# Transformer layer: latent and block attention, gated feed-forward, gated embedding

A Trainium2 kernel in Tile, and a series of changes to it. Each change is traced through the code, then its result is given.

The kernel walks a list of units; a unit is mostly a pair of 128-row weight tiles of one matrix product, and `group` ties the units that accumulate into the same PSUM banks. Weights arrive by DMA in the `raws` buffers, and `split_hi` and `split_lo` turn them into high and low F32R parts in ring places, which `three` multiplies in three matmuls. The gate and up groups after `g0` mix plain pairs (`product`) with pairs done by seven products (`seven`), whose results are combined in the tile `U`. Norms, rotations, transposes and attention heads run as generators that `step` advances as the units run. Tile's dependency tracking orders the engines, and slots of the `big` pool are reused by tag as earlier tiles end.

## The kernel

This version passes the check below. Parts that the changes do not touch are left out, as marked.

~~~python
from contextlib import ExitStack
import concourse.bass as bass
import concourse.tile as tile
from concourse import mybir
from concourse._compat import with_exitstack
F32 = mybir.dt.float32
F32R = mybir.dt.float32r
BF = mybir.dt.bfloat16
I32 = mybir.dt.int32
AF = mybir.ActivationFunctionType
ALU = mybir.AluOpType
AX = mybir.AxisListType
PSUM = bass.MemoryType.PSUM
SEQ, D = 256, 2048
NT = SEQ // 128
KD = D // 128
HM, HB = 8, 8
NOPE, ROPE, DH = 128, 64, 128
RANK, PLE, DFF = 512, 256, 5632
C_KV = HM * (NOPE + ROPE)
C_PE = C_KV + RANK
C_QB = C_PE + ROPE
C_KB = C_QB + HB * DH
C_VB = C_KB + HB * DH
EPS = 1e-6
NEG = -1e30
MAGIC = 12582912.0
TWO_PI = 6.283185307179586
@with_exitstack
def kernel_body(ctx, tc, x, p, positions, attn_norm, w_in, kv_norm, w_ukv, w_o, ffn_norm,
                             w_gate, w_up, w_down, ple_norm, w_ple_gate, w_ple_proj, final_norm,
                             inv_freq, out):
    nc = tc.nc
    ctx.enter_context(tc.manual_schedule())
    const = ctx.enter_context(tc.tile_pool(name="const", bufs=1))
    wpool = ctx.enter_context(tc.tile_pool(name="wpool", bufs=3))
    big = ctx.enter_context(tc.tile_pool(name="big", bufs=1))
    work = ctx.enter_context(tc.tile_pool(name="work", bufs=2))
    small = ctx.enter_context(tc.tile_pool(name="small", bufs=2))
    psum = ctx.enter_context(tc.tile_pool(name="psum", bufs=1, space=PSUM))
    bank = [psum.tile([128, 512], F32, name=f"bank{i}") for i in range(8)]
    B = {"acc": bank[0:4], "rot": bank[4:8], "next": 0}
    def obank():
        b = B["rot"][B["next"] % len(B["rot"])]
        B["next"] += 1
        return b
    def swap_banks():
        n, rot = B["next"] % len(B["rot"]), B["rot"]
        B["acc"], B["rot"], B["next"] = rot[n:] + rot[:n], B["acc"], 0
    aT = [big.tile([128, KD, SEQ], F32R, name=f"aT{i}") for i in range(2)]
    xt = big.tile([128, NT, D], F32, name="x", tag="xh")
    x_v = x.rearrange("b (t q) d -> q (b t) d", q=128)
    def load_x(dst, c0, c1):
        nc.sync.dma_start(dst[:, :, c0:c1], x_v[:, :, c0:c1])
    jp = const.tile([128, 128], I32, name="jp")
    nc.gpsimd.iota(jp, pattern=[[1, 128]], base=0, channel_multiplier=-1)
    tabs = big.tile([128, 1152], F32, name="tabs", tag="tabs")
    cos, sin = (tabs[:, i:i + 128].rearrange("q (t f) -> q t f", t=NT) for i in (0, 128))
# ... lines 59 to 61 left out
    posi = const.tile([128, NT], I32, name="posi")
    def load_small():
        nc.gpsimd.tensor_copy(inv[:, 0:1], xt[:, 0, 256:257])
        nc.gpsimd.dma_start(inv, bass.AP(tensor=inv_freq.tensor, offset=inv_freq.offset, ap=[[0, 128], [1, 64]]))
        nc.gpsimd.dma_start(posi, positions.rearrange("o (t q) -> q (o t)", q=128))
        for g, r0, n in ((kv_norm, 0, 4), (ffn_norm, 4, 16), (ple_norm, 20, 16)):
            nc.gpsimd.dma_start(growb[r0:r0 + n], g.rearrange("o (k q) -> (o k) q", q=128))
    warm = const.tile([128, 1], F32, name="warm0")
    nc.vector.memset(warm, 0.0)
    nc.scalar.copy(warm, warm)
    ident = const.tile([128, 128], F32, name="ident")
    nc.vector.tensor_scalar(ident, jp, 0.0, None, op0=ALU.is_equal)
# ... lines 74 to 76 left out
    gain = const.tile([128, 52], F32, name="gain")
    def gains(rows, c0):
        n = rows.shape[0]
        b = obank()
        nc.tensor.transpose(b[:, 0:n], rows, ident[:n, :n])
        nc.vector.tensor_copy(gain[:, c0:c0 + n], b[:, 0:n])
    zero = work.tile([128, 512], BF, name="junk", tag="junk")
    nc.vector.memset(zero, 0.0)
    def warm_up(n):
        wb = obank()
        for _ in range(n):
            nc.tensor.matmul(wb, zero[:, 0:128], zero, start=True, stop=True)
    warm_up(4)
    gains(growa, 0)
    G_ATT, G_KV, G_FFN, G_PLE = 0, 16, 20, 36
    def split_psum(hi, lo, ps, scale=None):
        if scale is None:
            nc.scalar.copy(hi, ps)
            nc.vector.tensor_tensor(lo, ps, hi.bitcast(F32), op=ALU.subtract)
        else:
            nc.scalar.mul(hi, ps, scale)
            nc.vector.scalar_tensor_tensor(lo, ps, scale, hi.bitcast(F32), op0=ALU.mult, op1=ALU.subtract)
    def act_transpose(src, k0, g0, dst, kd0=None, scaled=False, sums=None):
        kd0 = k0 if kd0 is None else kd0
        part = src[:, :, k0 * 128:k0 * 128 + 256]
# ... lines 102 to 125 left out
    def square_sum(src, acc):
        junk = work.tile([128, 512], BF, name="junk", tag="junk")
        nc.scalar.activation(junk[:, :src.shape[-1]], src, AF.Square, accum_out=acc)
    def make_rstd(ss, n, name):
        nt = ss.shape[1]
        v = small.tile([128, nt], F32, name="rs_v", tag="rs_v")
        nc.vector.tensor_reduce(v, ss, axis=AX.X, op=ALU.add)
        nc.vector.tensor_scalar(v, v, 1.0 / n, EPS, op0=ALU.mult, op1=ALU.add)
        s = small.tile([128, nt], F32, name="rs_s", tag="rs_s")
        nc.scalar.activation(s, v, AF.Sqrt)
        y = small.tile([128, nt], F32, name="rs_y", tag="rs_y")
        nc.vector.reciprocal(y, s)
        e = small.tile([128, nt], F32, name="rs_e", tag="rs_e")
# ... lines 139 to 141 left out
        r = const.tile([128, nt], F32, name=name)
# ... lines 143 to 145 left out
    class Unit:
        pass
    def group(name, srcs, ks, chunks, lhs, evac, pool=None, singles=0, per=2, sums=None, sevens=(), adding=(),
              order=None, swap=False, bank0=0, deep=False):
        pairs = [ks[i:i + 1] for i in range(singles)] + [ks[i:i + per] for i in range(singles, len(ks), per)]
        st = {"banks": None, "begun": set()}
        for i, pr in enumerate(pairs):
            u = Unit()
            u.name, u.srcs, u.ks, u.chunks, u.lhs, u.st = name, srcs, pr, chunks, lhs, st
            u.first, u.last, u.evac, u.pool = i == 0, i == len(pairs) - 1, evac, pool
            u.order = order or [(c, t) for c in range(len(chunks)) for t in range(NT)]
            u.idx, u.store, u.again = i, None, None
            u.strassen, u.sevens_first, u.sevens_end = i in sevens, i in sevens[:1], i in sevens[-1:]
            u.mixed, u.sums, u.swap, u.bank0, u.deep, u.adding = len(sevens) > 0, sums, swap, bank0, deep, i in adding
            units.append(u)
    raw = {}
    RING = 12
    raws = [wpool.tile([128, 2048], F32, name=f"raw{i}", tag=f"raw{i}", bufs=1) for i in range(3)]
    ring = [wpool.tile([128, RING * 512], F32R, name=f"ring{p}", tag=f"ring{p}", bufs=1) for p in "hl"]
    more = []
    asking = [-1]
    def load(i):
        if i >= len(units) or units[i].again or i in raw:
            return
        u = units[i]
        u.asked = asking[0]
        n = sum(c1 - c0 for _, c0, c1 in u.srcs)
        nk = len(u.ks)
        if u.raw >= len(raws):
            raws.append(big.tile([128, 2048], F32, name=f"raw{u.raw}", tag=f"f1{'hl'[u.raw - 3]}"))
        r = raws[u.raw][:, 0:nk * n].rearrange("q (k c) -> q k c", k=nk)
        o = 0
        for w, c0, c1 in u.srcs:
            k0 = u.ks[0]
            nc.sync.dma_start(r[:, :, o:o + c1 - c0],
                              w[k0 * 128:(k0 + nk) * 128, c0:c1].rearrange("(k q) c -> q k c", q=128))
            o += c1 - c0
        raw[i] = r
# ... lines 184 to 186 left out
    def plan(wide):
        last, at = {}, 0
        def job(i, kind, kks, places):
            nonlocal at
            u, jb = units[i], Job()
            jb.unit, jb.kind, jb.kks, jb.turn, jb.first = i, kind, kks, len(turns), None
            if u.store:
                jb.wait = len(turns) - 3
            else:
                top = RING + 4 if u.deep else RING
                while at >= top or (at < RING < at + places) or at + places > top:
                    at = 0 if at + 1 >= top else at + 1
                jb.first = at
                jb.wait = max(last.get(x, -1) for x in range(at, at + places))
                for x in range(at, at + places):
                    last[x] = len(turns)
                at += places
            jobs.append(jb)
            return jb
        order = [0, 1, 2]
        for i, u in enumerate(units):
            u.turns = []
            if u.again:
                continue
            if i == wide + 3:
                order = [3, 4] + order
            u.raw = order.pop(0)
            order.append(u.raw)
            nch, nk = len(u.chunks), len(u.ks)
            if u.strassen:
                todo = [[("11 22", (0,), 2)], [("21", (0,), 1)], [("t3 t1", (0,), 2)], [("t2 t4", (0,), 2)]]
            elif u.store or u.adding or not u.mixed:
                todo = [[("", tuple(range(nk)), nk * nch)]]
            else:
                todo = [[("", (kk,), nch)] for kk in range(nk)]
                if u.last:
                    todo = [[x for y in todo for x in y]]
            for t in todo:
                u.turns.append([job(i, *x) for x in t])
                turns.append(i)
    def parts_of(jb):
        u = units[jb.unit]
        if not hasattr(jb, "h"):
            c = sum(b - a for _, a, b in u.srcs)
            n = {"": c * len(jb.kks), "21": 512}.get(jb.kind, 1024)
            if jb.first is None:
                hl = [x.rearrange("q k c -> q (k c)") for x in parts_tile("wf", u.store, (len(jb.kks), c))]
            elif jb.first >= RING:
                if not more:
                    more.extend(big.tile([128, 2048], F32R, name=f"more{p}", tag=f"f2{p}") for p in "hl")
                o = (jb.first - RING) * 512
                hl = [x[:, o:o + n] for x in more]
            else:
                hl = [x[:, jb.first * 512:jb.first * 512 + n] for x in ring]
            jb.h, jb.l = hl
            for j, kk in enumerate(jb.kks if not jb.kind else ()):
                u.parts = getattr(u, "parts", {})
                u.parts[kk] = [x[:, j * c:j * c + c] for x in hl]
        return jb.h, jb.l
    def raw_of(jb):
        f = raw[jb.unit].rearrange("q k c -> q (k c)")
        c = f.shape[1] // len(units[jb.unit].ks)
        c0, c1 = {"11 22": (512, 1536), "21": (1536, 2048), "t3 t1": (0, 1024), "t2 t4": (1024, 2048),
                  "": (jb.kks[0] * c, (jb.kks[-1] + 1) * c)}[jb.kind]
        return f[:, c0:c1]
    def by_row_tile(n, *aps):
        return [x.rearrange("q (k c) -> q k c", k=n) for x in aps]
    def split_hi(jb, c0=0, c1=None, n=1):
        h, l, r = by_row_tile(n, *parts_of(jb), raw_of(jb))
        if units[jb.unit].adding:
            nc.scalar.mul(l, r, -1.0)
            nc.gpsimd.dma_start(l, r, accum_op=ALU.add)
        nc.scalar.copy(h[:, :, c0:c1], r[:, :, c0:c1])
    def split_lo(jb, c0=0, c1=None, n=1):
        if units[jb.unit].adding:
            return
        h, l, r = by_row_tile(n, *parts_of(jb), raw_of(jb))
        tt = nc.vector.tensor_tensor
        tt(l[:, :, c0:c1], r[:, :, c0:c1], h[:, :, c0:c1].bitcast(F32), op=ALU.subtract)
        if jb.kind in ("11 22", "21"):
# ... lines 267 to 272 left out
            else:
                tt(b21, b21, b22, op=ALU.subtract)
    def split(jb):
        split_hi(jb)
        split_lo(jb)
    def three(b, xs, h, l, start, stop):
        xh, xl = xs
        nc.tensor.matmul(b, xh, h, start=start, stop=False)
        nc.tensor.matmul(b, xl, h, start=False, stop=False)
        nc.tensor.matmul(b, xh, l, start=False, stop=stop)
    def take_banks(u):
        banks = u.st["banks"] = u.st["banks"] or {}
        for j, ct in enumerate(u.order):
            if ct not in banks:
                banks[ct] = B["acc"][(j + u.bank0) % 4] if u.pool is None else obank()
    def begins(u, key):
        new = key not in u.st["begun"]
        u.st["begun"].add(key)
        return new
    def product(u, kks):
        end = u.last and kks[-1] == len(u.ks) - 1
        take_banks(u)
        parts = u.parts if not u.again else units[u.again].parts
        for c, t in u.order:
            c0, c1 = u.chunks[c]
            b = u.st["banks"][c, t][:, 0:c1 - c0]
            for kk in kks:
                h, l = parts[kk]
                three(b, u.lhs(u.ks[kk], t), h[:, c0:c1], l[:, c0:c1], begins(u, (c, t)), end and kk == kks[-1])
            if end:
                if u.mixed and u.evac is not gate_add:
                    us = S["U"][:, t, c0:c1]
                    nc.vector.tensor_tensor(us, us, b, op=ALU.add)
                    u.evac(c, t, c0, c1, us)
                else:
                    u.evac(c, t, c0, c1, b)
        if end and u.mixed:
            B["acc"], B["rot"], B["next"] = u.st["free"], [u.st["banks"][ct] for ct in u.order], 0
        elif end and u.swap:
            swap_banks()
    def seven(u, turn):
        st = u.st
        if turn == 0 and u.sevens_first:
            take_banks(u)
            n = B["next"] % 4
            st["free"] = B["rot"][n:] + B["rot"][:n]
            B["rot"], B["next"] = [st["banks"][0, 1]] if u.first else [], 0
            st.update(zip(("m1", "m7", "m5", "m6"), st["free"]))
        h, l = u.turns[turn][0].h, u.turns[turn][0].l
        k = u.ks[0]
        a11, a12, a22 = u.lhs(k, 0), u.lhs(k + 1, 0), u.lhs(k + 1, 1)
        s1, s2, s3, s4 = (u.sums(k, j) for j in range(4))
        todo = ((("m1", a11), ("m3", s4)), (("m2", a12),), (("m7", s3), ("m5", s1)), (("m6", s2), ("m4", a22)))[turn]
        alone = {"m2": (1, 0), "m3": (0, 0), "m4": (1, 1)}
        for q, (m, xs) in enumerate(todo):
            b = st["banks"][alone[m]] if m in alone else st[m]
            three(b, xs, h[:, 512 * q:512 * q + 512], l[:, 512 * q:512 * q + 512], begins(u, alone.get(m, m)),
                  u.sevens_end and m not in alone)
        if turn == 3 and u.sevens_end:
            U = S["U"] = big.tile([128, NT, 1024], F32, name="U", tag="vb")
            c2, c1 = U[:, :, 0:512], U[:, :, 512:1024]
            tt = nc.vector.tensor_tensor
            nc.scalar.copy(c1[:, 0], st["m1"])
            tt(c2[:, 0], c1[:, 0], st["m6"], op=ALU.add)
            tt(c1[:, 1], c2[:, 0], st["m7"], op=ALU.add)
            tt(c2[:, 0], c2[:, 0], st["m5"], op=ALU.add)
            tt(c2[:, 1], c1[:, 1], st["m5"], op=ALU.add)
            B["rot"], B["next"] = st["free"], 0
    tasks, posts = [], []
    def add(gen, wait=0, front=False):
        tasks.insert(0 if front else len(tasks), [wait, gen])
    def step():
        for tk in list(tasks):
            if tk[0] > 0:
                tk[0] -= 1
                continue
            try:
                d = next(tk[1])
                tk[0] = (d or 1) - 1
            except StopIteration:
                tasks.remove(tk)
    def lhs_of(tiles):
        return lambda k, t: (tiles[0][:, k, t * 128:(t + 1) * 128], tiles[1][:, k, t * 128:(t + 1) * 128])
    def rotary_tables():
        pos = const.tile([128, NT], F32, name="pos")
        nc.gpsimd.tensor_copy(pos, posi)
        scr = work.tile([128, 4, NT, 64], F32, name="ra", tag="ra", bufs=1)
        ang, n, nh, pr = (scr[:, i] for i in range(4))
# ... lines 361 to 380 left out
        PI = 3.1415925
# ... lines 382 to 387 left out
    def rope(x1, x2, cs, sn, shape, o1=None, o2=None):
# ... lines 389 to 394 left out
        a = work.tile([128, 512], F32, name="ra", tag="ra", bufs=1)
# ... lines 396 to 406 left out
    att = big.tile([128, 3072], F32, name="att", tag="att")
    turn = {"P": 0, "pT": 0}
    rb_tile, kp_tile = att[:, 2304:2816], att[:, 2816:3072]
    def attention_tile(kind):
        n = turn[kind]
        turn[kind] += 1
        o = (n % 4) * 384 if kind == "P" else 1536 + (n % 2) * 384
        return att[:, o:o + 384]
    def scores(scale, qT, kT, qpe, pT):
# ... lines 416 to 422 left out
        P = attention_tile("P")
        nc.vector.scalar_tensor_tensor(P, s[:, 0:384], scale, mask, op0=ALU.mult, op1=ALU.add)
        nm = small.tile([128, 2], F32, name="nm", tag="nm")
        sm = small.tile([128, 2], F32, name="sm", tag="sm")
# ... lines 427 to 433 left out
        ri = small.tile([128, 2], F32, name="ri", tag="ri")
# ... lines 435 to 442 left out
    def values(v, pT, oT):
        o = obank()
        nc.tensor.matmul(o[:, 0:256], v(0), pT[:, 0:256], start=True, stop=False)
        nc.tensor.matmul(o[:, 128:256], v(1), pT[:, 256:384], start=False, stop=True)
        split_psum(oT[0], oT[1], o[:, 0:256])
# ... lines 448 to 451 left out
        def alloc():
            t.append(attention_tile("pT"))
            return t[0]
# ... lines 455 to 460 left out
    def head_moba(hh):
        def alloc():
            if "pTb" not in S:
                S["pTb"] = big.tile([128, 8, 384], F32, name="pTb", tag="xh")
            return S["pTb"][:, hh]
        yield from scores(DH ** -0.5, S["qk"][0][:, hh], S["qk"][1][:, hh], None, alloc)
        yield 1
        S["doneB"] += 1
    S = {"done": 0, "doneB": 0}
    ssx = const.tile([128, NT, 4], F32, name="ssx")
    ssc = const.tile([128, NT, 1], F32, name="ssc")
    def x_stats(j):
        for t in range(NT):
            square_sum(xt[:, t, j * 512:(j + 1) * 512], ssx[:, t, j:j + 1])
# ... lines 475 to 483 left out
                def rx():
                    S["rx"] = make_rstd(ssx, D, "rx")
# ... lines 486 to 488 left out
    def stage_tile(n):
        return big.tile([128, NT, n], F32, name="stage", tag="stage")
    def cs_b(tab, t, nh, half):
        src = tab[:, t, ::(64 // half)] if half != 64 else tab[:, t, :]
        return src[:, None, :].to_broadcast([128, nh, half])
    def after_ga():
        def g():
            st = S["ga"]
            S["qpT"] = big.tile([128, 2, 4, SEQ], F32, name="qpT", tag="f1l")
            ckt = big.tile([128, 2, 4, SEQ], F32R, name="ckvT", tag="f1h")
            ck = [ckt[:, 0], ckt[:, 1]]
            S["ckvT"] = ck
            for t in range(NT):
                square_sum(st[:, t, 0:512], ssc[:, t, 0:1])
            kp = kp_tile.rearrange("q (t a b) -> q t a b", t=NT, a=2)
            pe = st[:, :, 512:576]
            for i in range(2):
                rope(pe[:, :, 0:32], pe[:, :, 32:64], cos[:, :, ::2], sin[:, :, ::2], [128, NT, 32],
                     kp[:, :, i, 0:32], kp[:, :, i, 32:64])
            yield 1
            S["rc"] = make_rstd(ssc, RANK, "rc")
            act_transpose(st, 0, G_KV, ck)
            act_transpose(st, 2, G_KV, ck)
            yield 1
            b = obank()
            for t in range(NT):
                nc.tensor.transpose(b[:, t * 128:(t + 1) * 128], kp[:, t].rearrange("q a b -> q (a b)"), ident)
            nc.scalar.copy(kpeT, b[:, 0:256])
        add(g())
    def transpose_heads(src, col, n, dst):
        for i0 in range(0, n, 2):
            b = obank()
            for i in range(2):
                for t in range(NT):
                    nc.tensor.transpose(b[:, (2 * i + t) * 128:(2 * i + t + 1) * 128],
                                        src[:, t, col(i0 + i):col(i0 + i) + 128], ident)
            nc.scalar.copy(dst[:, i0:i0 + 2, :], b.rearrange("q (a s) -> q a s", a=2))
            yield 1
    def qk_tile():
        if "qk" not in S:
            S["qk"] = [big.tile([128, 8, SEQ], F32, name=f"qk{i}", tag=f"f2{'hl'[i]}") for i in range(2)]
        return S["qk"]
    def after_q_mla(half):
        def g():
            st = S["q"]
            qk = qk_tile()
            qpT = S["qpT"][:, half]
            qp = qpT[:, 0:2].rearrange("q i s -> q (i s)").rearrange("q (t h r) -> q t h r", t=NT, h=4)
            s4 = st.rearrange("q t (h r) -> q t h r", h=4)
            for t in range(NT):
                rope(s4[:, t, :, 128:160], s4[:, t, :, 160:192], cs_b(cos, t, 4, 32), cs_b(sin, t, 4, 32),
                     [128, 4, 32], qp[:, t, :, 0:32], qp[:, t, :, 32:64])
            yield 1
            yield from transpose_heads(st, lambda i: i * 192, 4, qk[0][:, 4 * half:4 * half + 4])
            b = obank()
            for j in range(2):
                for t in range(NT):
                    nc.tensor.transpose(b[:, (2 * j + t) * 128:(2 * j + t + 1) * 128],
                                        qp[:, t, 2 * j:2 * j + 2, :].rearrange("q a b -> q (a b)"), ident)
            for i in range(2):
                nc.gpsimd.memset(qpT[64 - 64 * i:128 - 64 * i, i::2], 0.0)
                nc.scalar.copy(qpT[64 * i:64 * i + 64, i::2], b[64 * i:64 * i + 64].rearrange("q (h s) -> q h s", h=2))
        add(g())
    def after_kv(half):
        def g():
            st = S["kv", half]
            qk = S["qk"]
            yield 1
            yield from transpose_heads(st, lambda i: i * 256, 4, qk[1][:, 4 * half:4 * half + 4])
            yield 1
            for i in range(4):
                add(head_mla(half, i), 0, True)
                yield 1
        add(g())
    def after_qk_moba(half):
        def g():
            st = S["qkb"]
            qk = S["qk"]
            s8 = st.rearrange("q t (h r) -> q t h r", r=128)
            for h0 in (0, 4):
                for t in range(NT):
                    sh = s8[:, t, h0:h0 + 4]
                    rope(sh[:, :, 0:64], sh[:, :, 64:128], cs_b(cos, t, 4, 64), cs_b(sin, t, 4, 64), [128, 4, 64])
                    yield 1
            yield 1
            while S["done"] < 4 + 4 * half:
                yield 1
            q = transpose_heads(st, lambda i: i * 128, 4, qk[0][:, 4 * half:4 * half + 4])
            k = transpose_heads(st, lambda i: 512 + i * 128, 4, qk[1][:, 4 * half:4 * half + 4])
            for _ in zip(q, k):
                yield 1
            while S["done"] < 8:
                yield 1
            for i in range(4):
                add(head_moba(4 * half + i), 0, True)
                if half == 0 or i != 1:
                    yield 1
        add(g())
    def parts_tile(name, slot, shape=(8, SEQ)):
        return [big.tile([128, *shape], F32R, name=name + s, tag=f"{slot}{s}") for s in "hl"]
    def after_v_moba():
        def g():
            S["oB"] = parts_tile("oB", "f1")
            v = S["vb"]
            for hh in range(8):
                while S["doneB"] <= hh:
                    yield 1
                values(lambda kt: v[:, kt, hh * 128:(hh + 1) * 128], S["pTb"][:, hh],
                       (S["oB"][0][:, hh, :], S["oB"][1][:, hh, :]))
                if hh % 2 == 1:
                    yield 1
            S["h"] = big.tile([128, NT, D], F32, name="h", tag="xh")
            for j in range(4):
                load_x(S["h"], j * 512, j * 512 + 512)
        add(g(), 1)
    def simple_evac(key, alloc, rstd, after, nb=4):
        left = {"n": nb}
        def f(c, t, c0, c1, b):
            if left["n"] == nb:
                S[key] = alloc()
            nc.scalar.mul(S[key][:, t, c0:c1], b, S[rstd][:, t:t + 1])
            left["n"] -= 1
            if left["n"] == 0:
                after()
        return f
# ... lines 614 to 617 left out
    def kv_alloc(half):
        if "uv" not in S:
            S["uv"] = big.tile([128, 2, NT, 1024], F32, name="uv", tag="xh")
        return S["uv"][:, half]
    def oM_alloc():
        S["oM"] = parts_tile("oM", "f0")
    oM_alloc()
    def ck_l(k, t):
        return lhs_of(S["ckvT"])(k, t)
    def ga_evac(c, t, c0, c1, b):
        if "ga" not in S:
            S["ga"] = stage_tile(576)
            S["vb"] = big.tile([128, NT, 1024], F32, name="vb", tag="vb")
        r = S["rx"][:, t:t + 1]
        if c == 0:
            nc.scalar.mul(S["ga"][:, t, 0:512], b, r)
        else:
            nc.scalar.mul(S["ga"][:, t, 512:576], b[:, 0:64], r)
            nc.scalar.mul(S["vb"][:, t, 0:384], b[:, 64:448], r)
            if t == 1:
                after_ga()
# ... lines 639 to 643 left out
    group("q1", [(wi, 768, 1536)], K16, [(0, 384), (384, 768)], a_l,
          simple_evac("q", lambda: stage_tile(768), "rx", lambda: after_q_mla(1)))
    group("u1", [(wu, 1024, 2048)], [0, 1, 2, 3], C2, ck_l,
          simple_evac(("kv", 1), lambda: kv_alloc(1), "rc", lambda: after_kv(1)))
    group("qk0", [(wi, C_QB, C_QB + 512), (wi, C_KB, C_KB + 512)], K16, C2, a_l,
          simple_evac("qkb", lambda: stage_tile(1024), "rx", lambda: after_qk_moba(0)))
    group("qk1", [(wi, C_QB + 512, C_KB), (wi, C_KB + 512, C_VB)], K16, C2, a_l,
          simple_evac("qkb", lambda: stage_tile(1024), "rx", lambda: after_qk_moba(1)))
    def v_evac(c, t, c0, c1, b):
        nc.scalar.mul(S["vb"][:, t, 384 + c0:384 + c1], b, S["rx"][:, t:t + 1])
        if (c, t) == (1, 1):
            after_v_moba()
    group("v", [(wi, C_VB + 384, C_VB + 1024)], K16, [(0, 320), (320, 640)], a_l, v_evac)
    def o_l(k, t):
        tl = S["oM"] if k < 8 else S["oB"]
        return lhs_of(tl)(k % 8, t)
    ssh = const.tile([128, NT, 4], F32, name="ssh")
    ssp = const.tile([128, NT, 4], F32, name="ssp")
    ssf = const.tile([128, NT, 5], F32, name="ssf")
    def add_evac(col0, ss, after):
        left = {"n": 4}
        def f(c, t, c0, c1, b):
            h = S["h"]
            hs = h[:, t, col0 + c0:col0 + c1]
            nc.vector.tensor_tensor(hs, hs, b, op=ALU.add)
            if ss is not None:
                q = (col0 + c0) // 512
                square_sum(hs, ss[:, t, q:q + 1])
            left["n"] -= 1
            if left["n"] == 0 and after is not None:
                after()
        return f
    def add_later(col0, after):
        left = {"n": 4}
        def f(c, t, c0, c1, b):
            if left["n"] == 4:
                S["copied"] = big.tile([128, NT, 1024], F32, name="copied", tag="vb")
            nc.scalar.copy(S["copied"][:, t, c0:c1], b)
            left["n"] -= 1
            if left["n"] == 0:
                nc.gpsimd.dma_start(S["h"][:, :, col0:col0 + 1024], S["copied"], accum_op=ALU.add)
                if after is not None:
                    after()
        return f
    def norm_half(k0, g0, ss=None, name=None):
        def after():
            def g():
                for k in range(k0, k0 + 8, 2):
                    act_transpose(S["h"], k, g0, aT)
                    if k == k0 and ss is not None:
                        S[name] = make_rstd(ss, D, name)
                    if k % 4 == 2:
                        yield 1
            add(g(), 1)
        return after
    SEVENS = 4
    def ffn_norm_half(k0):
        def after():
            def g():
                if k0 == 0:
                    S["nrm"] = stage_tile(1024).rearrange("q t (a b) -> q (t a) b", a=2).rearrange(
                        "q n (u v) -> q n u v", u=2)
                    S["sums"] = big.tile([128, 2, 4, 3, 128], F32R, name="sums", tag="att")
                    if SEVENS > 4:
                        S["sums4"] = big.tile([128, 2, SEVENS - 4, 3, 128], F32R, name="sums4", tag="tabs")
                    S["s4"] = big.tile([128, SEVENS, 128], F32, name="s4", tag="vb")
                    S["rs"] = make_rstd(ssh[:, :, 0:2], D // 2, "rs")
                    yield 1
                def scale(k):
                    for t in range(NT):
                        nc.scalar.mul(S["nrm"][:, (k // 2) % 2, t], S["h"][:, t, k * 128:k * 128 + 256], S["rs"][:, t:t + 1])
                scale(k0)
                if k0:
                    scale(k0 + 2)
                yield 1
                for k in range(k0, k0 + 8, 2):
                    sums = [*(sums_of(k, i) for i in range(2)), S["s4"][:, k // 2]] if k // 2 < SEVENS else None
                    act_transpose(S["h"], k, G_FFN, aT, scaled=True, sums=sums)
                    nx = k + (4 if k0 else 2)
                    if nx < k0 + 8:
                        scale(nx)
                    if k == 8:
                        rf = make_rstd(ssh, D, "rf0")
                        S["rf"] = const.tile([128, NT], F32, name="rf")
                        nc.vector.reciprocal(S["rf"], S["rs"])
                        nc.vector.tensor_tensor(S["rf"], S["rf"], rf, op=ALU.mult)
                    yield 1
            add(g(), 1 if k0 == 0 else 0)
        return after
    def sums_of(k, i):
        return S["sums"][:, i, k // 2] if k < 8 else S["sums4"][:, i, k // 2 - 4]
    def a_sums(k, j):
        if j == 3:
            return tuple(aT[i][:, k, 128:256] for i in range(2))
        return tuple(sums_of(k, i)[:, j] for i in range(2))
    def fourth_sums():
        split_psum(*(aT[i][:, 0:2 * SEVENS:2, 128:256] for i in range(2)), S["s4"])
    group("wo0", [(wo, 0, 1024)], K16, C2, o_l, add_evac(0, ssh, ffn_norm_half(0)))
    group("wo1", [(wo, 1024, 2048)], K16, C2, o_l, add_evac(1024, ssh, ffn_norm_half(8)), swap=True, deep=True)
    ffT = {}
    def gate_evac(c, t, c0, c1, b):
        if "ff" not in S:
            S["ff"] = stage_tile(1024)
        nc.scalar.activation(S["ff"][:, t, c0:c1], b, AF.Silu, scale=S["rf"][:, t:t + 1])
        if "s4" in S and (c, t) == (1, 1):
            fourth_sums()
            S.pop("s4")
    def gate_add(c, t, c0, c1, b):
        if "ff" not in S:
            S["ff"] = stage_tile(1024)
        nc.scalar.copy(S["ff"][:, t, c0:c1], b)
        if (c, t) == (0, 1):
            nc.gpsimd.dma_start(S["ff"], S["U"], accum_op=ALU.add)
            def silu():
                for i in range(NT):
                    nc.scalar.activation(S["ff"][:, i], S["ff"][:, i], AF.Silu, scale=S["rf"][:, i:i + 1])
                yield 1
            add(silu(), 4)
    def up_evac(ci, n, nb):
        left = {"n": nb}
        def f(c, t, c0, c1, b, off=0):
            st = S["ff"][:, t, c0 - off:c1 - off]
            nc.vector.scalar_tensor_tensor(st, b, S["rf"][:, t:t + 1], st, op0=ALU.mult, op1=ALU.mult)
            left["n"] -= 1
            if left["n"] == 0:
                turned = ff_transpose(ci, n, S.pop("ff"))
                if 0 < ci < 5:
                    S["turned"] = turned
                else:
                    add(turned, 1)
        return f
    def ff_transpose(ci, n, st):
        if ci == 5:
            ft = big.tile([128, 2, 6, SEQ], F32R, name="ffT", tag="att")
            tl = ffT[ci] = [ft[:, 0], ft[:, 1]]
        else:
            tl = ffT[ci] = parts_tile("ffT", "f0")
        for k in range(0, n // 128, 2):
            b = obank()
            for i in range(2):
                for t in range(NT):
# ... lines 785 to 788 left out
                yield 1
    def ff_l(k, t):
        ci, kk = divmod(k, 8)
        return lhs_of(ffT[ci])(kk, t)
    wg, wup, wd = w_gate[0], w_up[0], w_down[0]
    def mixed(name, order=((1, 0), (0, 0), (1, 1), (0, 1))):
        pairs = {'g0': '0 1 2 3 4 5 6 7'}.get(name, '4 5 S0 S1 6 S2 S3 7').split()
        n = [int(x.strip("S+")) for x in pairs]
        sevens = tuple(i for i, x in enumerate(pairs) if x[0] == "S")
        return dict(ks=[2 * x + i for x in n for i in range(2)], chunks=C2, lhs=a_l, sums=a_sums, sevens=sevens,
                    adding=tuple(i for i, x in enumerate(pairs) if x[-1] == "+"), order=list(order) if sevens else None,
                    swap=not sevens, deep=True)
    def gate(ci):
        group(f"g{ci}", [(wg, ci * 1024, ci * 1024 + 1024)], evac=gate_add if ci else gate_evac, **mixed(f"g{ci}"))
    def up(ci):
        group(f"u{ci}", [(wup, ci * 1024, ci * 1024 + 1024)], evac=up_evac(ci, 1024, 4), **mixed(f"u{ci}"))
    def gate_up(ci):
        c0 = ci * 1024
        ue = up_evac(ci, 512, 2)
        def both(c, t, a0, a1, b):
            if c == 0:
                gate_evac(c, t, a0, a1, b)
            else:
                ue(c, t, a0, a1, b, 512)
        group(f"gu{ci}", [(wg, c0, DFF), (wup, c0, DFF)], evac=both,
              **mixed(f"gu{ci}", order=((0, 0), (1, 0), (0, 1), (1, 1))))
    def down(k0, k1, name, ss=None, after=(None, None), halves=(0, 1)):
        for hc in halves:
            group(f"{name}{hc}", [(wd, hc * 1024, hc * 1024 + 1024)], list(range(k0, k1)), C2, ff_l,
                  (add_evac(hc * 1024, ss, after[hc]) if ss is not None else add_later(hc * 1024, after[hc])), swap=True, deep=True)
    for ci in range(5):
        gate(ci)
        if ci:
            down(8 * ci - 8, 8 * ci, f"d{ci}", halves=(0,))
        up(ci)
        if ci:
            down(8 * ci - 8, 8 * ci, f"d{ci}", after=(None, lambda: add(S.pop("turned"), 1)), halves=(1,))
    gate_up(5)
    down(32, 44, "dl", ssp, [norm_half(8 * hc, G_PLE, ssp if hc else None, "rp") for hc in range(2)])
    def p_l(k, t):
        return lhs_of([ffT[5][0][:, 4:6], ffT[5][1][:, 4:6]])(k, t)
    p_v = p[0, 0].rearrange("(t q) e -> q t e", q=128)
    def p_load():
        st = work.tile([128, NT, PLE], F32, name="ra", tag="ra", bufs=1)
        nc.sync.dma_start(st, p_v)
        fg = big.tile([128, D], F32, name="fg", tag="vb")
        S["fg"] = fg
        nc.sync.dma_start(fg, bass.AP(tensor=final_norm.tensor, offset=final_norm.offset, ap=[[0, 128], [1, D]]))
        yield 3
        b = obank()
        for i in range(2):
            for t in range(NT):
                nc.tensor.transpose(b[:, (2 * i + t) * 128:(2 * i + t + 1) * 128],
                                    st[:, t, i * 128:(i + 1) * 128], ident)
        split_psum(ffT[5][0][:, 4:6], ffT[5][1][:, 4:6], b.rearrange("q (a s) -> q a s", a=2))
    wpg, wpp = w_ple_gate[0], w_ple_proj[0]
    PE_B = {}
    def pe_evac(hc):
        def f(c, t, c0, c1, b):
            for o in range(0, 1024, 512):
                if c0 == o:
                    PE_B[hc * 1024 + c0, t] = b
        return f
    def pg_bank(b, t, col, n, off=0):
        st = S["sg"][:, t, col % 1024:col % 1024 + n]
        hs = S["h"][:, t, col:col + n]
        nc.scalar.activation(st, b[:, off:off + n], AF.Sigmoid, scale=S["rp"][:, t:t + 1])
        nc.vector.tensor_tensor(st, st, PE_B[col // 512 * 512, t][:, off:off + n], op=ALU.mult)
        nc.vector.tensor_tensor(hs, hs, st, op=ALU.add)
    def h_stats(t, col, n, i):
        square_sum(S["h"][:, t, col:col + n], ssf[:, t, i:i + 1])
    def times_gain(t, col):
        hs = S["h"][:, t, col:col + 512]
        nc.vector.tensor_tensor(hs, hs, S["fg"][:, col:col + 512], op=ALU.mult)
    def pg_evac(base):
        def f(c, t, c0, c1, b):
            if "sg" not in S:
                S["sg"] = stage_tile(1024)
            col = base + c0
            pg_bank(b, t, col, 512)
            def later():
                h_stats(t, col, 512, col // 512)
                yield 2
                times_gain(t, col)
            add(later(), 1)
            if base == 0 and (c, t) == (1, 1):
                S.pop("sg")
        return f
    def pg_last(c, t, c0, c1, b):
        h, col = S["h"], 1536
        v0 = small.tile([128, 1], F32, name="v0", tag="v0")
# ... lines 880 to 883 left out
        warm = small.tile([128, 1], F32, name="warm", tag="warm")
# ... lines 885 to 889 left out
        v1 = small.tile([128, 1], F32, name="v1", tag="v1")
        nc.vector.scalar_tensor_tensor(v1, ssf[:, t, 3:4], 1.0 / D, v0, op0=ALU.mult, op1=ALU.add)
        v = small.tile([128, 1], F32, name="v", tag="v")
        nc.vector.scalar_tensor_tensor(v, ssf[:, t, 4:5], 1.0 / D, v1, op0=ALU.mult, op1=ALU.add)
        s = small.tile([128, 1], F32, name="s", tag="s")
        nc.scalar.activation(s, v, AF.Sqrt)
        y = small.tile([128, 1], F32, name="y", tag="y")
        nc.vector.reciprocal(y, s)
        e = small.tile([128, 1], F32, name="e", tag="e")
# ... lines 899 to 902 left out
        r = small.tile([128, 1], F32, name="r", tag="r")
# ... lines 904 to 918 left out
    for t in range(NT):
        for i in range(4):
# ... lines 921 to 926 left out
            units[n0 + 4 * t + i].store = (None, "f2", None, "f0")[i] if not t else None
            units[n0 + 4 * t + i].bank0 = 2 + t
    wide = next(i for i, u in enumerate(units) if u.name == "g0")
    plan(wide)
    load(0)
    load(1)
# ... lines 933 to 935 left out
    load_x(xt, 512, 768)
    first = []
    for k in range(2):
        b = obank()
        first.append(b)
        for t in range(NT):
            nc.tensor.transpose(b[:, t * 128:(t + 1) * 128], xt[:, t, k * 128:(k + 1) * 128], ident)
    warm_up(4)
    split_psum(aT[0][:, 0, :], aT[1][:, 0, :], first[0][:, 0:256], gain[:, 0:1])
    split_hi(jobs[0], 0, 512)
    split_lo(jobs[0], 0, 512)
    split_psum(aT[0][:, 1, :], aT[1][:, 1, :], first[1][:, 0:256], gain[:, 1:2])
    split_hi(jobs[0], 512, 960)
    split_lo(jobs[0], 512, 960)
    split(jobs[1])
    add(prologue(), 1)
    nxt, j = 2, 0
    for i, u in enumerate(units):
        asking[0] = i
        load(i + 3)
        if i < 5:
            load_x(xt, 768 + 256 * i, 1024 + 256 * i)
        if u.name == "dl0" and u.idx == 2:
            add(p_load())
        for n in range(max(1, len(u.turns))):
            todo = []
            while nxt < len(jobs) and jobs[nxt].wait < j and jobs[nxt].unit <= i + 3 and \
                    (jobs[nxt].unit <= i + 2 or i >= wide and units[jobs[nxt].unit].asked < i):
                todo.append(jobs[nxt])
                nxt += 1
            summed = [jb for jb in todo if jb.kind in ("t3 t1", "t2 t4") and
                      any(x.unit == jb.unit and x.kind in ("11 22", "21") for x in todo)]
            ahead = [jb for jb in todo if jb not in summed] if i >= 5 else []
            for jb in ahead:
                split_hi(jb)
            if n % 2 == 0:
                step()
            for jb in todo:
                if i < 3:
                    for c0, c1 in units[jb.unit].chunks:
                        split_hi(jb, c0, c1, len(jb.kks))
                        split_lo(jb, c0, c1, len(jb.kks))
                    continue
                if jb not in ahead:
                    split_hi(jb)
                split_lo(jb)
            while posts:
                posts.pop()()
            done = jobs[nxt].unit - 1 if nxt < len(jobs) else len(units)
            for m in range(i + 4, min(done + 6, len(units)) if i >= wide else min(done + 4, wide + 3)):
                load(m)
            if u.strassen:
# ... lines 988 to 991 left out
_INS = ["x", "p", "positions", "attn_norm", "w_in", "kv_norm", "w_ukv", "w_o", "ffn_norm", "w_gate", "w_up",
        "w_down", "ple_norm", "w_ple_gate", "w_ple_proj", "final_norm"]
def kernel(**inputs):
# ... lines 995 to 999 left out
    for name in _INS:
        a = np.ascontiguousarray(inputs[name])
        arrays[f"in_{name}"] = a
        args.append(nc.dram_tensor(f"in_{name}", a.shape, mybir.dt.from_np(a.dtype), kind="ExternalInput").ap())
    inv = (10000.0 ** (-(np.arange(64, dtype=np.float64) * 2.0 / 128.0))).astype(np.float32).reshape(1, 64)
    arrays["in_inv_freq"] = inv
    args.append(nc.dram_tensor("in_inv_freq", inv.shape, mybir.dt.from_np(inv.dtype), kind="ExternalInput").ap())
    o = nc.dram_tensor("out_h", (1, SEQ, D), F32, kind="ExternalOutput").ap()
# ... lines 1008 to 1012 left out
~~~

## The check

Each version is built for the chip and then run in the instruction-level simulator with its race detector on. The run must end, and the outputs must be finite and agree with the reference within bounds. A version can fail by a data race (a PSUM bank conflict among them), a semaphore race, a deadlock, NaN or inf, wrong values, a read of memory that it has not written, or a refusal by the build. The simulator fills memory that was never written with NaN and refuses most reads of bytes that still belong to an earlier tile. Tile gives a tile its slot at its first write; tiles of one tag take their slots in the order in which the code first writes them, while other ready work may be reordered; a deadlock over slots is found when the kernel is built.

## Change 1, to the kernel above

~~~diff
--- before.py
+++ after.py
@@ -280,27 +280,21 @@
         nc.tensor.matmul(b, xh, h, start=start, stop=False)
         nc.tensor.matmul(b, xl, h, start=False, stop=False)
         nc.tensor.matmul(b, xh, l, start=False, stop=stop)
-    def take_banks(u):
-        banks = u.st["banks"] = u.st["banks"] or {}
-        for j, ct in enumerate(u.order):
-            if ct not in banks:
-                banks[ct] = B["acc"][(j + u.bank0) % 4] if u.pool is None else obank()
-    def begins(u, key):
-        new = key not in u.st["begun"]
-        u.st["begun"].add(key)
-        return new
     def product(u, kks):
-        end = u.last and kks[-1] == len(u.ks) - 1
-        take_banks(u)
+        begin, end = u.first and kks[0] == 0, u.last and kks[-1] == len(u.ks) - 1
+        if begin:
+            u.st["banks"] = u.st["banks"] or {}
+            for j, ct in enumerate(u.order):
+                u.st["banks"][ct] = B["acc"][(j + u.bank0) % 4] if u.pool is None else obank()
         parts = u.parts if not u.again else units[u.again].parts
         for c, t in u.order:
             c0, c1 = u.chunks[c]
             b = u.st["banks"][c, t][:, 0:c1 - c0]
             for kk in kks:
                 h, l = parts[kk]
-                three(b, u.lhs(u.ks[kk], t), h[:, c0:c1], l[:, c0:c1], begins(u, (c, t)), end and kk == kks[-1])
+                three(b, u.lhs(u.ks[kk], t), h[:, c0:c1], l[:, c0:c1], begin and kk == 0, end and kk == kks[-1])
             if end:
-                if u.mixed and u.evac is not gate_add:
+                if u.mixed:
                     us = S["U"][:, t, c0:c1]
                     nc.vector.tensor_tensor(us, us, b, op=ALU.add)
                     u.evac(c, t, c0, c1, us)
@@ -313,21 +307,20 @@
     def seven(u, turn):
         st = u.st
         if turn == 0 and u.sevens_first:
-            take_banks(u)
             n = B["next"] % 4
             st["free"] = B["rot"][n:] + B["rot"][:n]
-            B["rot"], B["next"] = [st["banks"][0, 1]] if u.first else [], 0
+            B["rot"] = []
             st.update(zip(("m1", "m7", "m5", "m6"), st["free"]))
+            st.update(m2=st["banks"][1, 0], m3=st["banks"][0, 0], m4=st["banks"][1, 1])
         h, l = u.turns[turn][0].h, u.turns[turn][0].l
         k = u.ks[0]
         a11, a12, a22 = u.lhs(k, 0), u.lhs(k + 1, 0), u.lhs(k + 1, 1)
         s1, s2, s3, s4 = (u.sums(k, j) for j in range(4))
         todo = ((("m1", a11), ("m3", s4)), (("m2", a12),), (("m7", s3), ("m5", s1)), (("m6", s2), ("m4", a22)))[turn]
-        alone = {"m2": (1, 0), "m3": (0, 0), "m4": (1, 1)}
         for q, (m, xs) in enumerate(todo):
-            b = st["banks"][alone[m]] if m in alone else st[m]
-            three(b, xs, h[:, 512 * q:512 * q + 512], l[:, 512 * q:512 * q + 512], begins(u, alone.get(m, m)),
-                  u.sevens_end and m not in alone)
+            alone = m in ("m2", "m3", "m4")
+            three(st[m], xs, h[:, 512 * q:512 * q + 512], l[:, 512 * q:512 * q + 512],
+                  u.sevens_first and not alone, u.sevens_end and not alone)
         if turn == 3 and u.sevens_end:
             U = S["U"] = big.tile([128, NT, 1024], F32, name="U", tag="vb")
             c2, c1 = U[:, :, 0:512], U[:, :, 512:1024]
@@ -673,18 +666,6 @@
             if left["n"] == 0 and after is not None:
                 after()
         return f
-    def add_later(col0, after):
-        left = {"n": 4}
-        def f(c, t, c0, c1, b):
-            if left["n"] == 4:
-                S["copied"] = big.tile([128, NT, 1024], F32, name="copied", tag="vb")
-            nc.scalar.copy(S["copied"][:, t, c0:c1], b)
-            left["n"] -= 1
-            if left["n"] == 0:
-                nc.gpsimd.dma_start(S["h"][:, :, col0:col0 + 1024], S["copied"], accum_op=ALU.add)
-                if after is not None:
-                    after()
-        return f
     def norm_half(k0, g0, ss=None, name=None):
         def after():
             def g():
@@ -748,17 +729,6 @@
         if "s4" in S and (c, t) == (1, 1):
             fourth_sums()
             S.pop("s4")
-    def gate_add(c, t, c0, c1, b):
-        if "ff" not in S:
-            S["ff"] = stage_tile(1024)
-        nc.scalar.copy(S["ff"][:, t, c0:c1], b)
-        if (c, t) == (0, 1):
-            nc.gpsimd.dma_start(S["ff"], S["U"], accum_op=ALU.add)
-            def silu():
-                for i in range(NT):
-                    nc.scalar.activation(S["ff"][:, i], S["ff"][:, i], AF.Silu, scale=S["rf"][:, i:i + 1])
-                yield 1
-            add(silu(), 4)
     def up_evac(ci, n, nb):
         left = {"n": nb}
         def f(c, t, c0, c1, b, off=0):
@@ -799,7 +769,7 @@
                     adding=tuple(i for i, x in enumerate(pairs) if x[-1] == "+"), order=list(order) if sevens else None,
                     swap=not sevens, deep=True)
     def gate(ci):
-        group(f"g{ci}", [(wg, ci * 1024, ci * 1024 + 1024)], evac=gate_add if ci else gate_evac, **mixed(f"g{ci}"))
+        group(f"g{ci}", [(wg, ci * 1024, ci * 1024 + 1024)], evac=gate_evac, **mixed(f"g{ci}"))
     def up(ci):
         group(f"u{ci}", [(wup, ci * 1024, ci * 1024 + 1024)], evac=up_evac(ci, 1024, 4), **mixed(f"u{ci}"))
     def gate_up(ci):
@@ -815,7 +785,7 @@
     def down(k0, k1, name, ss=None, after=(None, None), halves=(0, 1)):
         for hc in halves:
             group(f"{name}{hc}", [(wd, hc * 1024, hc * 1024 + 1024)], list(range(k0, k1)), C2, ff_l,
-                  (add_evac(hc * 1024, ss, after[hc]) if ss is not None else add_later(hc * 1024, after[hc])), swap=True, deep=True)
+                  add_evac(hc * 1024, ss, after[hc]), swap=True, deep=True)
     for ci in range(5):
         gate(ci)
         if ci:
~~~

The change replaces take_banks and begins with start flags computed from u.first and u.sevens_first, and routes gate and down results through gate_evac and add_evac, removing gate_add and add_later. Two things are to be checked: whether every bank that product and seven accumulate into is started by exactly its first matmul, and whether gate_evac and add_evac read only finished sums from U and the banks.

`group` makes one `st` per group, and `u.first` holds only for unit 0. `begin and kk == 0` is therefore true once per (c, t), in the call holding that unit's row tile 0, and that call also picks the banks. In '4 5 S0 S1 6 S2 S3 7' unit 0 is plain pair 4, so it starts all four acc banks. `u.sevens_first` holds only at index 2, S0, whose turns name m1, m7, m5 and m6 once each. m2, m3 and m4 are banks (1, 0), (0, 0) and (1, 1), already started, and `alone` keeps their start false. By the Trainium skill's PSUM page a start clears one 2 KiB bank's bits; each bank tile is exactly that large. Every bank starts once.

`end` needs index 7, after S3 at index 6 filled `U`: m1 at (1, 0), m1+m6+m5 at (0, 0), m1+m6+m7 at (1, 1), m1+m6+m7+m5 at (0, 1). `product` adds the finished bank into `us` once and hands `us` to `gate_evac`, so Silu sees the whole sum. `g0` and the down groups have no sevens; their evacuations receive `b` after the last row tile, and `add_evac` adds it once to h.

Verdict: it passes the check.

Result: the version passed the check.

## Change 2, to the kernel above

~~~diff
--- before.py
+++ after.py
@@ -37,6 +37,7 @@
     big = ctx.enter_context(tc.tile_pool(name="big", bufs=1))
     work = ctx.enter_context(tc.tile_pool(name="work", bufs=2))
     small = ctx.enter_context(tc.tile_pool(name="small", bufs=2))
+    dram = ctx.enter_context(tc.tile_pool(name="dram", bufs=1, space=bass.MemoryType.DRAM))
     psum = ctx.enter_context(tc.tile_pool(name="psum", bufs=1, space=PSUM))
     bank = [psum.tile([128, 512], F32, name=f"bank{i}") for i in range(8)]
     B = {"acc": bank[0:4], "rot": bank[4:8], "next": 0}
@@ -193,8 +194,8 @@
             if u.store:
                 jb.wait = len(turns) - 3
             else:
-                top = RING + 4 if u.deep else RING
-                while at >= top or (at < RING < at + places) or at + places > top:
+                top = (RING + 8 if wide + 8 <= i < back else RING + 4) if u.deep else RING
+                while at >= top or any(at < x < at + places for x in (RING, RING + 4)) or at + places > top:
                     at = 0 if at + 1 >= top else at + 1
                 jb.first = at
                 jb.wait = max(last.get(x, -1) for x in range(at, at + places))
@@ -204,6 +205,7 @@
             jobs.append(jb)
             return jb
         order = [0, 1, 2]
+        back = next(i for i, u in enumerate(units) if u.name == "dl0")
         for i, u in enumerate(units):
             u.turns = []
             if u.again:
@@ -235,7 +237,9 @@
                 if not more:
                     more.extend(big.tile([128, 2048], F32R, name=f"more{p}", tag=f"f2{p}") for p in "hl")
                 o = (jb.first - RING) * 512
-                hl = [x[:, o:o + n] for x in more]
+                if o >= 2048 and len(more) == 2:
+                    more.extend(big.tile([128, 2, 2048], F32R, name="most", tag="xh")[:, p] for p in range(2))
+                hl = [x[:, o % 2048:o % 2048 + n] for x in more[2 * (o // 2048):][:2]]
             else:
                 hl = [x[:, jb.first * 512:jb.first * 512 + n] for x in ring]
             jb.h, jb.l = hl
@@ -681,7 +685,7 @@
             nc.scalar.copy(S["copied"][:, t, c0:c1], b)
             left["n"] -= 1
             if left["n"] == 0:
-                nc.gpsimd.dma_start(S["h"][:, :, col0:col0 + 1024], S["copied"], accum_op=ALU.add)
+                nc.gpsimd.dma_start(S["hd"][:, :, col0:col0 + 1024], S["copied"], accum_op=ALU.add)
                 if after is not None:
                     after()
         return f
@@ -728,6 +732,9 @@
                         nc.vector.reciprocal(S["rf"], S["rs"])
                         nc.vector.tensor_tensor(S["rf"], S["rf"], rf, op=ALU.mult)
                     yield 1
+                if k0:
+                    S["hd"] = dram.tile([128, NT, D], F32, name="hd")
+                    nc.gpsimd.dma_start(S["hd"], S["h"])
             add(g(), 1 if k0 == 0 else 0)
         return after
     def sums_of(k, i):
@@ -824,6 +831,9 @@
         if ci:
             down(8 * ci - 8, 8 * ci, f"d{ci}", after=(None, lambda: add(S.pop("turned"), 1)), halves=(1,))
     gate_up(5)
+    def h_back():
+        S["h"] = big.tile([128, NT, D], F32, name="h", tag="xh")
+        nc.gpsimd.dma_start(S["h"], S["hd"])
     down(32, 44, "dl", ssp, [norm_half(8 * hc, G_PLE, ssp if hc else None, "rp") for hc in range(2)])
     def p_l(k, t):
         return lhs_of([ffT[5][0][:, 4:6], ffT[5][1][:, 4:6]])(k, t)
@@ -955,6 +965,8 @@
         load(i + 3)
         if i < 5:
             load_x(xt, 768 + 256 * i, 1024 + 256 * i)
+        if u.name == "dl0" and u.idx == 1:
+            h_back()
         if u.name == "dl0" and u.idx == 2:
             add(p_load())
         for n in range(max(1, len(u.turns))):
~~~

The change keeps the running residual in a DRAM tile hd during the feed-forward part, lends slot xh to four more ring places per part through most, and reloads h in h_back. Two things are to be checked: whether the copy of h into hd is issued before most is first written, and whether every matmul reading most and every accumulation into hd precedes h_back's reload.

The copy of h ends the `ffn_norm_half(8)` task, added when wo1 finishes, and only units from `wide + 8` on may take places 16 to 19. `i < back` keeps dl0 off those places, and `h_back` is issued at dl0's second unit, after the products and accumulations of every earlier group. Neither order touches what decides, which arises inside one job.

The line `more.extend(big.tile([128, 2, 2048], F32R, name="most", tag="xh")[:, p] for p in range(2))` is a generator, so `big.tile` runs once per p. Two separate tiles of tag xh result: `more[2]` views the first, `more[3]` the second. Pool big has `bufs=1`.

For the first job on such a place, `split_hi` writes h, and the first tile takes the only slot. `split_lo` then issues `tt(l[:, :, c0:c1], r[:, :, c0:c1], h[:, :, c0:c1].bitcast(F32), op=ALU.subtract)`. Its write to l needs a slot for the second tile. That slot frees only when the first tile's readers finish, and this same instruction is one of them, followed by the matmuls in `three`. The subtraction waits for itself, and the build deadlocks.

Verdict: it deadlocks.

Result: the version deadlocked.

~~~text
DeadlockException: Deadlock detected!
Tile most_3120 (needed by I-3123, InstTensorTensor from kernel.py::269) is waiting for a slot of tag 'xh' of pool 'big' (bufs=1); all of that tag's slots are held by most_3119.
If the tiles on a line above must be live at the same time, raise bufs= for their tag or give some of them another tag.
  line 1020, in kernel: with tile.TileContext(nc) as tc:
~~~

## Change 3, to the kernel above

~~~diff
--- before.py
+++ after.py
@@ -209,7 +209,7 @@
             if u.again:
                 continue
             if i == wide + 3:
-                order = [3, 4] + order
+                order = [3] + order
             u.raw = order.pop(0)
             order.append(u.raw)
             nch, nk = len(u.chunks), len(u.ks)
@@ -300,7 +300,7 @@
                 h, l = parts[kk]
                 three(b, u.lhs(u.ks[kk], t), h[:, c0:c1], l[:, c0:c1], begins(u, (c, t)), end and kk == kks[-1])
             if end:
-                if u.mixed and u.evac is not gate_add:
+                if u.mixed:
                     us = S["U"][:, t, c0:c1]
                     nc.vector.tensor_tensor(us, us, b, op=ALU.add)
                     u.evac(c, t, c0, c1, us)
@@ -673,18 +673,6 @@
             if left["n"] == 0 and after is not None:
                 after()
         return f
-    def add_later(col0, after):
-        left = {"n": 4}
-        def f(c, t, c0, c1, b):
-            if left["n"] == 4:
-                S["copied"] = big.tile([128, NT, 1024], F32, name="copied", tag="vb")
-            nc.scalar.copy(S["copied"][:, t, c0:c1], b)
-            left["n"] -= 1
-            if left["n"] == 0:
-                nc.gpsimd.dma_start(S["h"][:, :, col0:col0 + 1024], S["copied"], accum_op=ALU.add)
-                if after is not None:
-                    after()
-        return f
     def norm_half(k0, g0, ss=None, name=None):
         def after():
             def g():
@@ -748,17 +736,6 @@
         if "s4" in S and (c, t) == (1, 1):
             fourth_sums()
             S.pop("s4")
-    def gate_add(c, t, c0, c1, b):
-        if "ff" not in S:
-            S["ff"] = stage_tile(1024)
-        nc.scalar.copy(S["ff"][:, t, c0:c1], b)
-        if (c, t) == (0, 1):
-            nc.gpsimd.dma_start(S["ff"], S["U"], accum_op=ALU.add)
-            def silu():
-                for i in range(NT):
-                    nc.scalar.activation(S["ff"][:, i], S["ff"][:, i], AF.Silu, scale=S["rf"][:, i:i + 1])
-                yield 1
-            add(silu(), 4)
     def up_evac(ci, n, nb):
         left = {"n": nb}
         def f(c, t, c0, c1, b, off=0):
@@ -799,7 +776,7 @@
                     adding=tuple(i for i, x in enumerate(pairs) if x[-1] == "+"), order=list(order) if sevens else None,
                     swap=not sevens, deep=True)
     def gate(ci):
-        group(f"g{ci}", [(wg, ci * 1024, ci * 1024 + 1024)], evac=gate_add if ci else gate_evac, **mixed(f"g{ci}"))
+        group(f"g{ci}", [(wg, ci * 1024, ci * 1024 + 1024)], evac=gate_evac, **mixed(f"g{ci}"))
     def up(ci):
         group(f"u{ci}", [(wup, ci * 1024, ci * 1024 + 1024)], evac=up_evac(ci, 1024, 4), **mixed(f"u{ci}"))
     def gate_up(ci):
@@ -815,7 +792,7 @@
     def down(k0, k1, name, ss=None, after=(None, None), halves=(0, 1)):
         for hc in halves:
             group(f"{name}{hc}", [(wd, hc * 1024, hc * 1024 + 1024)], list(range(k0, k1)), C2, ff_l,
-                  (add_evac(hc * 1024, ss, after[hc]) if ss is not None else add_later(hc * 1024, after[hc])), swap=True, deep=True)
+                  add_evac(hc * 1024, ss, after[hc]), swap=True, deep=True)
     for ci in range(5):
         gate(ci)
         if ci:
~~~

The change adds one extra raw buffer instead of two at unit wide + 3, and replaces gate_add and add_later with gate_evac and add_evac. Two things are to be checked: whether gate_evac and add_evac receive complete sums from U and the banks, and whether each load issued up to done + 5 writes a raws buffer whose previous unit has already been split.

With `if u.mixed:`, `product` adds each finished bank into `S["U"]`, filled by the last seven-product unit, and passes `us` to `gate_evac`. The down groups are not mixed, so `add_evac` gets the bank after its last row tile. These sums are complete, and each is added once.

The rotation now holds four buffers: units wide, wide+1 and wide+2 use the old three in turn, wide+3 uses number 3, and from there unit m shares its buffer with unit m-4. `done = jobs[nxt].unit - 1`, so unit done+1 still has an unsplit job, while the loop calls `load(m)` up to m = done+5. Units done+1 and done+5 share a buffer.

At i = wide this already bites. Unit wide+3 is asked for at that unit, so `asked < i` fails and it cannot be split there. If done is wide+2, `load(wide+7)` overwrites its buffer; a smaller done overwrites another unsplit unit. `raws` tiles are long-lived, so Tile simply orders the later split after the newer DMA: no race, no slot wait. `raw_of` then reads four units ahead, and the products use the wrong weight rows.

Verdict: it gives wrong values.

Result: the version gave wrong values.

~~~text
output 0 (1, 256, 2048): relative error 1.206e+00 (under 2e-2 is asked for); farthest at (0, 92, 261): -6.093776702880859 for 11.025168418884277
~~~

## Change 4, on top of change 1

~~~diff
--- before.py
+++ after.py
@@ -280,19 +280,25 @@
         nc.tensor.matmul(b, xh, h, start=start, stop=False)
         nc.tensor.matmul(b, xl, h, start=False, stop=False)
         nc.tensor.matmul(b, xh, l, start=False, stop=stop)
+    def take_banks(u):
+        banks = u.st["banks"] = u.st["banks"] or {}
+        for j, ct in enumerate(u.order):
+            if ct not in banks:
+                banks[ct] = B["acc"][(j + u.bank0) % 4] if u.pool is None else obank()
+    def begins(u, key):
+        new = key not in u.st["begun"]
+        u.st["begun"].add(key)
+        return new
     def product(u, kks):
-        begin, end = u.first and kks[0] == 0, u.last and kks[-1] == len(u.ks) - 1
-        if begin:
-            u.st["banks"] = u.st["banks"] or {}
-            for j, ct in enumerate(u.order):
-                u.st["banks"][ct] = B["acc"][(j + u.bank0) % 4] if u.pool is None else obank()
+        end = u.last and kks[-1] == len(u.ks) - 1
+        take_banks(u)
         parts = u.parts if not u.again else units[u.again].parts
         for c, t in u.order:
             c0, c1 = u.chunks[c]
             b = u.st["banks"][c, t][:, 0:c1 - c0]
             for kk in kks:
                 h, l = parts[kk]
-                three(b, u.lhs(u.ks[kk], t), h[:, c0:c1], l[:, c0:c1], begin and kk == 0, end and kk == kks[-1])
+                three(b, u.lhs(u.ks[kk], t), h[:, c0:c1], l[:, c0:c1], begins(u, (c, t)), end and kk == kks[-1])
             if end:
                 if u.mixed:
                     us = S["U"][:, t, c0:c1]
@@ -307,20 +313,21 @@
     def seven(u, turn):
         st = u.st
         if turn == 0 and u.sevens_first:
+            take_banks(u)
             n = B["next"] % 4
             st["free"] = B["rot"][n:] + B["rot"][:n]
-            B["rot"] = []
+            B["rot"], B["next"] = [st["banks"][0, 1]] if u.first else [], 0
             st.update(zip(("m1", "m7", "m5", "m6"), st["free"]))
-            st.update(m2=st["banks"][1, 0], m3=st["banks"][0, 0], m4=st["banks"][1, 1])
         h, l = u.turns[turn][0].h, u.turns[turn][0].l
         k = u.ks[0]
         a11, a12, a22 = u.lhs(k, 0), u.lhs(k + 1, 0), u.lhs(k + 1, 1)
         s1, s2, s3, s4 = (u.sums(k, j) for j in range(4))
         todo = ((("m1", a11), ("m3", s4)), (("m2", a12),), (("m7", s3), ("m5", s1)), (("m6", s2), ("m4", a22)))[turn]
+        alone = {"m2": (1, 0), "m3": (0, 0), "m4": (1, 1)}
         for q, (m, xs) in enumerate(todo):
-            alone = m in ("m2", "m3", "m4")
-            three(st[m], xs, h[:, 512 * q:512 * q + 512], l[:, 512 * q:512 * q + 512],
-                  u.sevens_first and not alone, u.sevens_end and not alone)
+            b = st["banks"][alone[m]] if m in alone else st[m]
+            three(b, xs, h[:, 512 * q:512 * q + 512], l[:, 512 * q:512 * q + 512], begins(u, alone.get(m, m)),
+                  u.sevens_end and m not in alone)
         if turn == 3 and u.sevens_end:
             U = S["U"] = big.tile([128, NT, 1024], F32, name="U", tag="vb")
             c2, c1 = U[:, :, 0:512], U[:, :, 512:1024]
@@ -677,7 +684,7 @@
                         yield 1
             add(g(), 1)
         return after
-    SEVENS = 4
+    SEVENS = 5
     def ffn_norm_half(k0):
         def after():
             def g():
~~~

The change restores take_banks and begins for choosing and starting banks, and raises SEVENS from 4 to 5 while the list in mixed stays the same. Two things are to be checked: whether begins starts each bank once across product and seven, and whether every aT block that fourth_sums overwrites is afterwards read only as a fourth sum by seven.

`begun` is one set per group. `product` uses keys (c, t); `seven` maps m2, m3 and m4 through `alone` to (1, 0), (0, 0) and (1, 1), and uses the names m1, m7, m5 and m6 for the rest. The first `three` on a key gets start, every later one does not, and `take_banks` leaves chosen banks alone. Each bank starts once.

`fourth_sums` writes `aT[i][:, 0:2 * SEVENS:2, 128:256]`. With 5 that is row tiles 0, 2, 4, 6 and 8, columns of t = 1, replaced by `S["s4"]`. It runs at the (1, 1) evacuation of `g0`, after g0's products. In `seven` the block (k, t = 1) is read only through `a_sums(k, 3)`, as the fourth sum; the plain operands are (k, 0), (k+1, 0) and (k+1, 1). That covers tiles 0, 2, 4 and 6.

Tile 8 belongs to pair 4, and '4 5 S0 S1 6 S2 S3 7' has it without S. `product` therefore multiplies `lhs(8, 1)`, now a sum instead of the activations, by weight tile 8. Every mixed group from `u0` on adds this into token rows 128 to 255, so those rows of the output are wrong.

Verdict: it gives wrong values.

Result: the version gave wrong values.

~~~text
output 0 (1, 256, 2048): relative error 4.838e-01 (under 2e-2 is asked for); farthest at (0, 204, 333): -3.7431817054748535 for 5.199746131896973
~~~

## Change 5, to the kernel above

~~~diff
--- before.py
+++ after.py
@@ -193,8 +193,8 @@
             if u.store:
                 jb.wait = len(turns) - 3
             else:
-                top = RING + 4 if u.deep else RING
-                while at >= top or (at < RING < at + places) or at + places > top:
+                top = RING + 6 if i >= wide + 3 else RING + 4 if u.deep else RING
+                while at >= top or at + places > top or any(at < x < at + places for x in (RING, RING + 4)):
                     at = 0 if at + 1 >= top else at + 1
                 jb.first = at
                 jb.wait = max(last.get(x, -1) for x in range(at, at + places))
@@ -235,7 +235,13 @@
                 if not more:
                     more.extend(big.tile([128, 2048], F32R, name=f"more{p}", tag=f"f2{p}") for p in "hl")
                 o = (jb.first - RING) * 512
-                hl = [x[:, o:o + n] for x in more]
+                if o >= 2048:
+                    if len(more) == 2:
+                        most = big.tile([128, 2, 1024], F32R, name="most", tag="f1l")
+                        more.extend(most[:, x] for x in range(2))
+                    hl = [x[:, o - 2048:o - 2048 + n] for x in more[2:]]
+                else:
+                    hl = [x[:, o:o + n] for x in more[:2]]
             else:
                 hl = [x[:, jb.first * 512:jb.first * 512 + n] for x in ring]
             jb.h, jb.l = hl
@@ -300,7 +306,7 @@
                 h, l = parts[kk]
                 three(b, u.lhs(u.ks[kk], t), h[:, c0:c1], l[:, c0:c1], begins(u, (c, t)), end and kk == kks[-1])
             if end:
-                if u.mixed and u.evac is not gate_add:
+                if u.mixed:
                     us = S["U"][:, t, c0:c1]
                     nc.vector.tensor_tensor(us, us, b, op=ALU.add)
                     u.evac(c, t, c0, c1, us)
@@ -673,18 +679,6 @@
             if left["n"] == 0 and after is not None:
                 after()
         return f
-    def add_later(col0, after):
-        left = {"n": 4}
-        def f(c, t, c0, c1, b):
-            if left["n"] == 4:
-                S["copied"] = big.tile([128, NT, 1024], F32, name="copied", tag="vb")
-            nc.scalar.copy(S["copied"][:, t, c0:c1], b)
-            left["n"] -= 1
-            if left["n"] == 0:
-                nc.gpsimd.dma_start(S["h"][:, :, col0:col0 + 1024], S["copied"], accum_op=ALU.add)
-                if after is not None:
-                    after()
-        return f
     def norm_half(k0, g0, ss=None, name=None):
         def after():
             def g():
@@ -696,7 +690,7 @@
                         yield 1
             add(g(), 1)
         return after
-    SEVENS = 4
+    SEVENS = 5
     def ffn_norm_half(k0):
         def after():
             def g():
@@ -748,17 +742,6 @@
         if "s4" in S and (c, t) == (1, 1):
             fourth_sums()
             S.pop("s4")
-    def gate_add(c, t, c0, c1, b):
-        if "ff" not in S:
-            S["ff"] = stage_tile(1024)
-        nc.scalar.copy(S["ff"][:, t, c0:c1], b)
-        if (c, t) == (0, 1):
-            nc.gpsimd.dma_start(S["ff"], S["U"], accum_op=ALU.add)
-            def silu():
-                for i in range(NT):
-                    nc.scalar.activation(S["ff"][:, i], S["ff"][:, i], AF.Silu, scale=S["rf"][:, i:i + 1])
-                yield 1
-            add(silu(), 4)
     def up_evac(ci, n, nb):
         left = {"n": nb}
         def f(c, t, c0, c1, b, off=0):
@@ -792,14 +775,14 @@
         return lhs_of(ffT[ci])(kk, t)
     wg, wup, wd = w_gate[0], w_up[0], w_down[0]
     def mixed(name, order=((1, 0), (0, 0), (1, 1), (0, 1))):
-        pairs = {'g0': '0 1 2 3 4 5 6 7'}.get(name, '4 5 S0 S1 6 S2 S3 7').split()
+        pairs = {'g0': '0 1 2 3 4 5 6 7'}.get(name, '5 6 S0 S1 S2 S3 S4 7').split()
         n = [int(x.strip("S+")) for x in pairs]
         sevens = tuple(i for i, x in enumerate(pairs) if x[0] == "S")
         return dict(ks=[2 * x + i for x in n for i in range(2)], chunks=C2, lhs=a_l, sums=a_sums, sevens=sevens,
                     adding=tuple(i for i, x in enumerate(pairs) if x[-1] == "+"), order=list(order) if sevens else None,
                     swap=not sevens, deep=True)
     def gate(ci):
-        group(f"g{ci}", [(wg, ci * 1024, ci * 1024 + 1024)], evac=gate_add if ci else gate_evac, **mixed(f"g{ci}"))
+        group(f"g{ci}", [(wg, ci * 1024, ci * 1024 + 1024)], evac=gate_evac, **mixed(f"g{ci}"))
     def up(ci):
         group(f"u{ci}", [(wup, ci * 1024, ci * 1024 + 1024)], evac=up_evac(ci, 1024, 4), **mixed(f"u{ci}"))
     def gate_up(ci):
@@ -815,14 +798,14 @@
     def down(k0, k1, name, ss=None, after=(None, None), halves=(0, 1)):
         for hc in halves:
             group(f"{name}{hc}", [(wd, hc * 1024, hc * 1024 + 1024)], list(range(k0, k1)), C2, ff_l,
-                  (add_evac(hc * 1024, ss, after[hc]) if ss is not None else add_later(hc * 1024, after[hc])), swap=True, deep=True)
+                  add_evac(hc * 1024, ss, after[hc]), swap=True, deep=True)
     for ci in range(5):
         gate(ci)
         if ci:
             down(8 * ci - 8, 8 * ci, f"d{ci}", halves=(0,))
         up(ci)
         if ci:
-            down(8 * ci - 8, 8 * ci, f"d{ci}", after=(None, lambda: add(S.pop("turned"), 1)), halves=(1,))
+            down(8 * ci - 8, 8 * ci, f"d{ci}", after=(None, lambda: add(S.pop("turned"), 0)), halves=(1,))
     gate_up(5)
     down(32, 44, "dl", ssp, [norm_half(8 * hc, G_PLE, ssp if hc else None, "rp") for hc in range(2)])
     def p_l(k, t):
~~~

The change adds two ring places per part in a tile most of slot f1l, makes pair 4 a seven-product pair, drops gate_add and add_later, and starts turned sooner. Two things are to be checked: whether no raws tile of slot f1l is still in use once most is written, and whether pair 4's blocks in sums4 and aT are what seven expects.

`raws[4]` is allocated with tag `f1{'hl'[u.raw - 3]}`, which is f1l, in a pool with `bufs=1`. Unit wide+4 is its first user, loaded four or more units before the mixed groups multiply, and `order.append(u.raw)` brings it back every fifth unit to the end of the list. `most` asks for the same tag.

From `wide + 3` on, top is 18. Four-place jobs cannot begin at 16, since 20 exceeds 18, but u0's jobs take one or two places, 47 in all, and may not cross 16, so one begins there. Its `split_hi` issues `nc.scalar.copy(h[:, :, c0:c1], r[:, :, c0:c1])`, the first write of `most`. The slot is held by `raws[4]` until its last reader. Those readers include `split_hi` copies of units groups later, which the code issues after the waiting copy on ScalarE, where `tc.manual_schedule()` keeps the written order, and which reuse ring places that matmuls after those on `most` must free first. The copy waits for the slot, the slot for later copies, and they for this one: deadlock.

Pair 4 itself is consistent: `sums4` has its one block, `s4` five, and every mixed list after g0 names it S4.

Verdict: it deadlocks.

Result: the version deadlocked.

~~~text
DeadlockException: Deadlock detected!
Tile most_3122 (needed by I-3123, InstTensorCopy from kernel.py::265) is waiting for a slot of tag 'f1l' of pool 'big' (bufs=1); all of that tag's slots are held by raw4_2895.
If the tiles on a line above must be live at the same time, raise bufs= for their tag or give some of them another tag.
  line 991, in kernel: with tile.TileContext(nc) as tc:
~~~
